# A change to a kernel

A Trainium2 kernel in raw Bass. Each change is traced through the code before it is run; then its result is given, and at the end why.

## The inputs

From the reference program:

~~~python
D_MODEL = 1024
BATCH = 1
SEQ = 512
DEPTH = 2
N_META = 16
NORM_EPS = 1e-6
SSM_D_INNER = 2 * D_MODEL
SSM_HEAD_DIM = 64
SSM_HEADS = SSM_D_INNER // SSM_HEAD_DIM
SSM_GROUPS = 4
SSM_HEADS_PER_GROUP = SSM_HEADS // SSM_GROUPS
SSM_STATE = 128
SSM_CONV = 4
SSM_CHUNK = 256
SSM_CONV_DIM = SSM_D_INNER + 2 * SSM_GROUPS * SSM_STATE
SSM_IN_DIM = SSM_D_INNER + SSM_CONV_DIM + SSM_HEADS
SB_HEAD_DIM = 64
SB_HEADS = D_MODEL // SB_HEAD_DIM
SB_WIDTH = SB_HEADS * SB_HEAD_DIM
SB_Q_BLOCK = 128
D_FF = 256 * ((8 * D_MODEL // 3 + 255) // 256)
FFN_CONV = 3
CHUNK = 64
LEFT_CHUNKS = 8
BAND = LEFT_CHUNKS + 1
ATTN_HEAD_DIM = 64
ATTN_HEADS = D_MODEL // ATTN_HEAD_DIM
MAX_REL = 256
DN_HEAD_DIM = 128
DN_HEADS = D_MODEL // DN_HEAD_DIM
DN_WIDTH = DN_HEADS * DN_HEAD_DIM
CONV_K = 4
D_FF_2 = 4 * D_MODEL
EPS = 1e-6
N_MIXERS = 2
N_ATTN_LAYERS = (DEPTH + 1) // 2
N_DN_LAYERS = DEPTH // 2
_drawn_inputs = setup_inputs
def setup_inputs(seed=0):
    out = dict(first_inputs(seed))
    for name, value in second_inputs(seed + 1).items():
        if name != "x":
            out[name + "_2"] = value
    return out
def setup_inputs(seed=0):
    import zlib
    import numpy as np
    out = dict(_drawn_inputs(seed))
    spreads = {}
    factors = {'kv_norm': 4.79,
     'sb_norm': 8.0,
     'ffn_norm': 2.884,
     'ffn_conv_b': 2.796,
     'attn_norm_2': 8.0,
     'attn_rel_bias_2': 4.111,
     'dn_norm_2': 3.619,
     'dn_head_norm_2': 6.276,
     'mlp_norm_2': 3.118,
     'final_norm_2': 2.872}
    for name, (base, spread) in spreads.items():
        noise = np.random.default_rng([zlib.crc32(name.encode()), seed]).standard_normal(out[name].shape)
        drawn = base * np.exp(spread * noise) if base else spread * noise
        out[name] = jnp.asarray(drawn.astype(out[name].dtype))
    for name, factor in factors.items():
        out[name] = (out[name] * factor).astype(out[name].dtype)
    return out
~~~

## The kernel

This version passes the check below. Parts that the changes do not touch are left out, as marked.

~~~python
from contextlib import ExitStack
import concourse.bass as bass
from concourse import mybir
F32 = mybir.dt.float32
F32R = mybir.dt.float32r
ACT = mybir.ActivationFunctionType
ALU = mybir.AluOpType
AX = mybir.AxisListType.X
P = 128
D = 1024
KT = D // P
META = 16
# ... lines 13 to 73 left out
def build_program(nc, slabs, params, x_in, rel_in, consts_in, out):
    ctx = ExitStack()
    with ctx:
        sems = {}
        def S(name):
            if name not in sems:
                sems[name] = ctx.enter_context(nc.semaphore(name))
            return sems[name]
# ... lines 82 to 129 left out
        ps = ctx.enter_context(nc.psum_tensor("ps", [P, 8, 512], F32))
# ... lines 131 to 141 left out
        def col(name, k=0, rows=slice(0, P)):
            return par[rows, PARAM_AT[name] + k:PARAM_AT[name] + k + 1]
# ... lines 144 to 157 left out
        def slab_hi(act, s, i=0):
            n = s + AHEAD
            act.wait_ge(S(f"w_loaded{n % RING}"), 16 * (n // RING + 1) + 16 * i)
            act.activation(w_high[:, n % RING, :], w_raw[:, n % RING, :], ACT.Copy).then_inc(S("w_hi"), 1)
        def slab_lo(dve, s, i=0):
            n = s + AHEAD
            dve.wait_ge(S("w_hi"), n + 1 + 4 * i)
            dve.tensor_tensor(w_low[:, n % RING, :], w_raw[:, n % RING, :],
                              w_high[:, n % RING, :].bitcast(F32), ALU.subtract).then_inc(S("w_lo"), 1)
# ... lines 167 to 216 left out
        def blocks_pe(pe, s, bank, hi, lo, b0, b1, k0, start, stop, T=LA):
# ... lines 218 to 267 left out
        def split_hi(act, n, xi, kt, gain, T, gk=0):
            sem, v = after_residual(n, kt)
            act.wait_ge(sem, v)
            act.activation(xh[:, kt, 0:T], hv(kt, T), ACT.Copy, scale=gain_col(gain, gk + kt))\
               .then_inc(S("x_hi"), 1)
        def split_lo(dve, xi, kt, gain, T, gk=0):
            dve.wait_ge(S("x_hi"), KT * xi + kt + 1)
            dve.scalar_tensor_tensor(xl[:, kt, 0:T], hv(kt, T), gain_col(gain, gk + kt),
                                     xh[:, kt, 0:T].bitcast(F32), ALU.mult, ALU.subtract).then_inc(S("x_lo"), 1)
# ... lines 277 to 309 left out
        def residual_act(act, name, T, n=None, split=None, join=False, first=0):
            s0, kgs = SLAB0[name], KGS[name]
            for u in range(KT):
# ... lines 313 to 322 left out
                elif n == 9:
# ... lines 324 to 329 left out
                    act.activation(hv(u, T), hv(u, T), ACT.Copy, scale=col("final_norm_2", u)).then_inc(S("y_gain"), 1)
# ... lines 331 to 375 left out
        def ffn_dve(dve, layer, n, split):
# ... lines 377 to 380 left out
            for r, k in enumerate(FFN_ROUNDS):
# ... lines 382 to 385 left out
                def hid_lo(q, i):
                    dve.wait_ge(S("mid_hi"), mid0 + q + 1 + 2 * i)
                    dve.tensor_tensor(tile_of(ml, q + 2 * i, TD), t1[:, q, 0:TD], tile_of(mh, q + 2 * i, TD).bitcast(F32),
                                      ALU.subtract).then_inc(S("mid_lo"), 1)
# ... lines 390 to 410 left out
        def ffn_act(act, layer, n, n_next, split):
# ... lines 412 to 415 left out
            for r, k in enumerate(FFN_ROUNDS):
# ... lines 417 to 421 left out
                def body(j, i):
# ... lines 423 to 429 left out
                    else:
                        act.wait_ge(S("hidden"), g0 + q + 1 + 2 * i)
                        act.activation(tile_of(mh, q + 2 * i, TD), t1[:, q, 0:TD], ACT.Copy).then_inc(S("mid_hi"), 1)
# ... lines 433 to 440 left out
        def mlp_dve(dve, layer, n, split):
            stats_dve(dve, n)
            for r in range(MT // KT):
                name = f"mlp{layer}_up{r}"
                mid0, u0 = MID0[f"mlp{layer}"] + KT * r, 32 * layer + KT * r
                def hid_lo(j, i):
                    dve.wait_ge(S("mid_hi"), mid0 + j + 1 + 4 * i)
                    dve.wait_ge(S("squared"), u0 + j + 1 + 4 * i)
                    dve.tensor_tensor(ml[:, bass.ds(j + 4 * i, 1), 0:SEQ].rearrange("p a t -> p (a t)"),
                                      t2[:, j % 2, 0:SEQ],
                                      mh[:, bass.ds(j + 4 * i, 1), 0:SEQ].rearrange("p a t -> p (a t)").bitcast(F32),
                                      ALU.subtract).then_inc(S("mid_lo"), 1)
# ... lines 453 to 524 left out
        def vtok_pe(pe, src, T, sem, base, first, bank=4):
# ... lines 526 to 535 left out
        def vtok_dve(dve, dst, T, first, bank=4):
# ... lines 537 to 603 left out
        def ssd_pe(pe):
# ... lines 605 to 640 left out
            def prep(g, k):
# ... lines 642 to 648 left out
                elif k == BT:
                    for c in range(3):
                        mm = pe.transpose(ps[:, b, P * c:P * c + P], bc_t[:, g, P * c:P * c + P], ident[:])
                elif k < U:
# ... lines 653 to 660 left out
            def y_pair(p):
# ... lines 662 to 667 left out
                both = [(64 * z, 64 * (e + z), 2 * p + z) for z in range(2)]
                for i in range(4):
                    for po, d, hh in both:
                        pe.matmul(ps[po:po + 64, Y_BANK, P * i:P * i + P], x_tok[:, g % 2, i, d:d + 64],
                                  dec[:, hh % 4, P * i:P * i + P], start=True, stop=True, skip_group_check=True)
                for po, d, hh in both:
                    pe.matmul(ps[po:po + 64, Y_BANK + 1, 0:META], x_tok[:, g % 2, 3, d:d + 64], ext[:, hh, :],
                              start=True, stop=False, skip_group_check=True)
                for po, d, hh in both:
# ... lines 677 to 756 left out
        def ssd_act(act):
# ... lines 758 to 788 left out
            def pick_pair(p):
                op = act.activation(pick2[:, p % 2, :].rearrange("p (a n) -> p a n", a=2),
                                    pick_r[:, 2 * p:2 * p + 2].rearrange("p (a o) -> p a o", o=1).to_broadcast((P, 2, 64)),
                                    ACT.Copy)
# ... lines 793 to 809 left out
            def group_hi(g, f):
                t = 4 * g + f
                act.wait_ge(S("hg_full"), t + 1)
                act.activation(hg_hi[:, t, :], X[:, t, :], ACT.Copy).then_inc(S("hg_hi"), 1)
            def take_prep(g, k):
# ... lines 815 to 818 left out
                elif k == BT:
                    dst, src = bc_t[:, g, 0:3 * P], ps[:, b, 0:3 * P]
                elif k < U:
# ... lines 822 to 825 left out
                act.activation(dst, src, ACT.Copy).then_inc(S("ssd_prep_taken"), 1)
# ... lines 827 to 834 left out
            for j in range(XT):
                if j:
                    slab_hi(act, Z0 + j)
                if j == 2:
# ... lines 839 to 841 left out
                    for rows, k in ((R32, 0), (R_LO, SSM_HEADS), (R_NONE, 0)):
                        act.activation(pick_r[rows, :], ident[rows, k:k + SSM_HEADS], ACT.Copy)
                    act.activation(sel_r[:], ident, ACT.Copy).then_inc(S("ssd_split"), 1)
                if j == 7:
                    act.wait_ge(S("ssd_scan"), 1)
                    act.activation(a_two[R2, :], a_rows[R2, :], ACT.Copy)
# ... lines 848 to 900 left out
        def ssd_dve(dve):
# ... lines 902 to 915 left out
            def decay_rows():
# ... lines 917 to 929 left out
                dve.tensor_scalar(later_r[:], causal, 1.0, BIG, ALU.subtract, ALU.mult).then_inc(S("ssd_split"), 1)
# ... lines 931 to 937 left out
            def source():
                dve.wait_ge(S("ssd_split"), 3)
                dve.tensor_tensor(source_rows, a_rows[R32, :], ln_rows, ALU.subtract)
                dve.tensor_tensor(a_two[R_LO, :], a_rows[R_LO, :], a_two[R_LO, :].bitcast(F32), ALU.subtract)\
                   .then_inc(S("ssd_split"), 1)
            def tokens():
# ... lines 944 to 950 left out
                dve.tensor_tensor(w_tok[:].rearrange("p c h -> p (c h)"), ps[:, 6, 160:256],
                                  a_tok[:, 0:3, :].rearrange("p c h -> p (c h)"), ALU.subtract)
                for t, n, i in ((ext, P, 3), (corner, META, 4)):
                    dve.tensor_tensor(t[0:n, :, :], ps[0:n, 5, :].rearrange("p (h t) -> p h t", h=SSM_HEADS),
                                      a_tok[0:n, i, :].rearrange("p (h o) -> p h o", o=1)
                                      .to_broadcast((n, SSM_HEADS, META)), ALU.subtract)
# ... lines 957 to 1006 left out
            def group_lo(g, f):
                t = 4 * g + f
                dve.wait_ge(S("hg_hi"), t + 1)
                dve.tensor_tensor(hg_lo[:, t, :], X[:, t, :], hg_hi[:, t, :].bitcast(F32),
                                  ALU.subtract).then_inc(S("hg_lo"), 1)
# ... lines 1012 to 1067 left out
            for w in range(SSM_HEADS - FIRST_OUT, 4 * KT):
# ... lines 1069 to 1074 left out
                elif w == 19:
# ... lines 1076 to 1079 left out
                elif w == 20:
                    group_lo(last, 2)
                    group_lo(last, 3)
                elif w > 3 * KT:
# ... lines 1084 to 1156 left out
        def sb_pe(pe):
            gemm(pe, "k", xh, xl, LA, ready=(S("x_lo"), 16), norm=2)
            def v_half(f, half, bank):
                s = SV + 2 * f
                if half == 0:
# ... lines 1162 to 1164 left out
                    elif f > 1:
# ... lines 1166 to 1287 left out
        def sb_act(act):
            stats_act(act, 2, LA)
            for j in range(KT):
# ... lines 1291 to 1295 left out
                act.activation(mh[:, j, :], h[:, j, :], ACT.Copy, scale=col("sb_norm", j)).then_inc(S("x_hi"), 1)
# ... lines 1297 to 1323 left out
            def softplus_hi(hh):
                if hh:
                    act.wait_ge(S("sb_sums"), 3 * hh)
                for k in range(3):
                    act.wait_ge(S("sb_masked"), 3 * hh + k + 1)
                    for high, o, e, part in SP_SPLIT:
                        if part == k:
                            op = act.activation(high, sp_t[:, hh % 2, o:e], ACT.Copy)
                    op.then_inc(S("sb_sp_hi"), 1)
            def out_hi(hh):
                po, b0 = 64 * (hh % 2), sb_base(hh)
                act.wait_ge(S("sb_values"), hh + 1)
                for bk, c, l0, m in O_PIECES:
                    op = act.activation(o_hi[po:po + 64, hh // 2, l0:l0 + m], ps[po:po + 64, b0 + bk, c:c + m], ACT.Copy)
                op.then_inc(S("sb_o_hi"), 1)
            act.activation(tri_r[:], neg_tri, ACT.Copy).then_inc(S("sb_tri"), 1)
# ... lines 1340 to 1354 left out
        def sb_dve(dve):
            stats_dve(dve, 2)
            for j in range(KT):
# ... lines 1358 to 1360 left out
                dve.scalar_tensor_tensor(ml[:, j, :], h[:, j, :], col("sb_norm", j), mh[:, j, :].bitcast(F32),
                                         ALU.mult, ALU.subtract).then_inc(S("x_lo"), 1)
# ... lines 1363 to 1392 left out
            def softplus_lo(hh):
                for k in range(3):
# ... lines 1395 to 1397 left out
                    for high, o, e, part in SP_SPLIT:
                        if part == k:
                            op = dve.tensor_tensor(sp_lo[:, hh % 2, o:e], sp_t[:, hh % 2, o:e], high.bitcast(F32), ALU.subtract)
                    op.then_inc(S("sb_sp_lo"), 1)
            def out_lo(hh):
                po, b0 = 64 * (hh % 2), sb_base(hh)
                dve.wait_ge(S("sb_o_hi"), hh + 1)
                for bk, c, l0, m in O_PIECES:
                    op = dve.tensor_tensor(o_lo[po:po + 64, hh // 2, l0:l0 + m], ps[po:po + 64, b0 + bk, c:c + m],
                                           o_hi[po:po + 64, hh // 2, l0:l0 + m].bitcast(F32), ALU.subtract)
# ... lines 1408 to 1430 left out
            for hh in range(NH):
# ... lines 1432 to 1442 left out
                elif hh % 2:
# ... lines 1444 to 1547 left out
        def rel_pe(pe):
# ... lines 1549 to 1632 left out
            for hh in range(NH):
                if hh + 1 < NH:
                    scores(hh + 1)
                for k in range(3):
# ... lines 1637 to 1643 left out
                    elif k == 1:
# ... lines 1645 to 1648 left out
                        elif hh % 2:
# ... lines 1650 to 1653 left out
        def rel_act(act):
# ... lines 1655 to 1664 left out
            def take_t(hh):
# ... lines 1666 to 1668 left out
                act.activation(probT[:, hh % 2, 0:512], ps[:, 3, :], ACT.Copy).then_inc(S("rel_ta"), 1)
            def out_hi(p):
                act.wait_ge(S("rel_values"), p + 1)
                act.activation(mh[:, p, 0:SEQ], ps[:, O_BANK, :], ACT.Copy).then_inc(S("rel_o_hi"), 1)
# ... lines 1673 to 1690 left out
        def rel_dve(dve):
            slab_lo(dve, SR)
            join_dve(dve)
            def take_unit(n):
# ... lines 1695 to 1699 left out
                elif kind == 1:
# ... lines 1701 to 1742 left out
            def out_lo(p):
                dve.wait_ge(S("rel_o_hi"), p + 1)
                dve.tensor_tensor(ml[:, p, 0:SEQ], ps[:, O_BANK, :], mh[:, p, 0:SEQ].bitcast(F32),
                                  ALU.subtract).then_inc(S("rel_o"), 1)
# ... lines 1747 to 1770 left out
            for hh in range(NH):
# ... lines 1772 to 1787 left out
                elif hh % 2:
# ... lines 1789 to 1806 left out
        CH = 4
        take = scratch("dn_", A0, A_SIZE)
        k_tok = take("k_tok", CH, D)
        big = [take(f"big{i}", CH, P) for i in range(8)]
        t1a = [sb(f"dn_t{i}", CH, P, at=at) for i, at in enumerate(
            [T1_AT, T1_AT + 2048, T2_AT, T2_AT + 2048, PAD_AT, PAD_AT + 2048, CACC_AT, CACC_AT + 2048])]
        take_c = scratch("dnc_", C0, C_SIZE)
        big += t1a + [take_c("c0", CH, P), take_c("c1", CH, P)]
# ... lines 1815 to 1818 left out
        gc_tok = take_b("gc_tok", CH, DH)
        be_tok = take_b("be_tok", CH, DH)
        nbe_tok = take_b("nbe_tok", CH, DH)
        glast = [take_b(f"glast{z}", CH) for z in range(2)]
        eglast = [take_b(f"eglast{z}", CH) for z in range(2)]
        kfac = [take_b(f"kfac{z}", CH) for z in range(2)]
        dneg = take_b("dneg", 1)
        KB, QG, BV, DM, LT, PM, XM, XTM, KD = range(9)
# ... lines 1827 to 1847 left out
        HALF_P = P // 2
        DN_TOP, DN_LOW = slice(0, HALF_P), slice(HALF_P, P)
        DN_PARTS = 2
        DN_CP = CH // DN_PARTS
        DN_STEP = 2 // DN_PARTS
        def dn_packed(t, q, rows=slice(0, P)):
            return t[rows, DN_CP * q:DN_CP * q + DN_CP, 0:HALF_P]
        def dn_packed_bank(bank, q, rows=slice(0, P)):
            return ps[rows, bank, HALF_P * DN_CP * q:HALF_P * DN_CP * (q + 1)].rearrange("p (a b) -> p a b", b=HALF_P)
        def dn_turn_bank(b0, q):
            return b0 + (2 if DN_PARTS == 1 else 2 * q)
        dn_ident = levels[:, 6, 0:HALF_P]
        def dn_over_chunks(m):
            return m.rearrange("p (o n) -> p o n", o=1).to_broadcast((P, CH, HALF_P))
        def dn_pe(pe):
# ... lines 1863 to 1869 left out
            def after_z(j):
# ... lines 1871 to 1880 left out
                    to_tokens(lambda f: v_tmp[:, f, :], j - 1, 1, 2)
                elif j == 5:
                    pe.wait_ge(S("vtok_taken"), 4)
                    pe.wait_ge(S("dn_scan"), CH)
                    pe.wait_ge(S("dn_softplus"), 5)
                    for c in range(CH):
                        pe.transpose(ps[:, 1, 8 * c:8 * c + 8], g_rows[R8, P * c:P * c + P], ident[R8, R8])
                    for c in range(CH):
                        mm = pe.transpose(ps[:, 3, 8 * c:8 * c + 8], ab_t[RB, P * c:P * c + P], ident[RB, RB])
                    mm.then_inc(S("dn_rows_t"), 1)
                elif j == 6:
                    pe.wait_ge(S("dn_tok"), 2)
                    pe.wait_ge(S("l2_done"), 8)
                    to_tokens(lambda f: X[:, 8 + f, :], 0, *K_BANKS[0])
                elif j == 7:
                    pe.wait_ge(S("l2_ln"), 16)
                    for i in (1, 3, 2):
                        if i == 3:
                            pe.wait_ge(S("k_tokens"), 1)
                        to_tokens(lambda f: X[:, 8 + f, :], i, *K_BANKS[i])
            gemm(pe, "dn_z", xh, xl, SEQ, between=after_z)
            pe.wait_ge(S("tile_taken"), tiles_out("dn_z"))
            pe.wait_ge(S("l2_done"), 16)
            pe.wait_ge(S("k_tokens"), 2)
            def out_sums(pr):
                for z in range(2):
                    pe.wait_ge(S("dn_osq"), 2 * pr + z + 1)
                    pe.wait_ge(S("dn_kb"), min(2 * pr + 2 + z + 1, DH))
                    pe.matmul(ps[:, 4 * z + 1, :], ones[:, 0:P], osq[z][:, 0:SEQ], start=True, stop=True)\
                      .then_inc(S("dn_osum"), 1)
            for pr in range(DH // 2):
                both = [(z, 2 * pr + z, 4 * z, buf[z]) for z in range(2)]
                for z, hh, b0, w in both:
                    if pr:
                        pe.wait_ge(S("dn_vnew"), 8 * (pr - 1) + 6 + z + 1)
                    elif z:
                        pe.wait_ge(S("vtok_taken"), 6)
                    pe.matmul(ps[:, b0, :], ident[R8, hh:hh + 1].to_broadcast((DH, P)), g_rows[R8, 0:SEQ],
                              start=True, stop=True)
                    pe.matmul(ps[:, b0 + 1, :], ident[RB, 32 + hh:33 + hh].to_broadcast((DH, P)), ab_t[RB, 0:SEQ],
                              start=True, stop=True).then_inc(S("dn_bc"), 1)
                for z, hh, b0, w in both:
                    pe.wait_ge(S("dn_kb"), hh + 1)
                    if pr:
                        pe.wait_ge(S("dn_oraw"), hh - 1)
                        pe.wait_ge(S("dn_state"), 6 * (pr - 1) + 4 + z + 1)
                    for c in range(CH):
                        pe.matmul(ps[:, b0 + 2, P * c:P * c + P], kc(hh, c), w[KB][:, c, :], start=True, stop=True)
                    for c in range(CH):
                        mm = pe.matmul(ps[:, b0 + 3, P * c:P * c + P], kc(hh, c), X[:, hh, P * c:P * c + P],
                                       start=True, stop=True)
                    mm.then_inc(S("dn_kk"), 1)
                def dn_turn(bank, c, a):
                    for r in (DN_TOP, DN_LOW):
                        mm = pe.matmul(ps[r, bank, HALF_P * c:HALF_P * c + HALF_P], a[r, c, 0:HALF_P], ident[r, r],
                                       start=True, stop=True, skip_group_check=True)
                    return mm
                def dn_block(bank, c, a, b):
                    for r in (DN_TOP, DN_LOW):
                        mm = pe.matmul(ps[r, bank, HALF_P * c:HALF_P * c + HALF_P], a[r, c, 0:HALF_P], b[r, c, 0:HALF_P],
                                       start=True, stop=True, skip_group_check=True)
                    return mm
                for z, hh, b0, w in both:
                    pe.wait_ge(S("dn_l0"), hh + 1)
                    for c in range(CH):
                        mm = dn_turn(b0 + 2, c, w[KB])
                    mm.then_inc(S("dn_pw"), 2)
                    if z == 0 and pr:
                        out_sums(pr - 1)
                for k in range(1, 6):
                    for z, hh, b0, w in both:
                        if k == 1:
                            pe.wait_ge(S("dn_glast"), hh + 1)
                        pe.wait_ge(S("dn_lk"), 10 * pr + 2 * (k - 1) + z + 1)
                        for q in range(DN_PARTS):
                            pe.wait_ge(S("dn_xm"), 24 * pr + 4 * (k - 1) + 2 * z + DN_STEP * (q + 1))
                            for c in range(DN_CP * q, DN_CP * q + DN_CP):
# ... lines 1958 to 1971 stand in the diff
                            pe.wait_ge(S("dn_xt"), 28 * pr + 4 * k + 2 * z + DN_STEP * (q + 1))
                            for c in range(DN_CP * q, DN_CP * q + DN_CP):
                                mm = dn_turn(dn_turn_bank(b0, q), c, w[XTM])
                            mm.then_inc(S("dn_pt"), DN_STEP)
                for z, hh, b0, w in both:
                    for q in range(DN_PARTS):
                        pe.wait_ge(S("dn_xm"), 24 * pr + 20 + 2 * z + DN_STEP * (q + 1))
                        for c in range(DN_CP * q, DN_CP * q + DN_CP):
                            mm = pe.matmul(ps[DN_LOW, b0 + 2 * q, HALF_P * c:HALF_P * c + HALF_P], w[LT][DN_TOP, c, HALF_P:P], w[XM][DN_TOP, c, 0:HALF_P],
                                           start=True, stop=True, skip_group_check=True)
                        mm.then_inc(S("dn_pw"), DN_STEP)
                for z, hh, b0, w in both:
# ... lines 1984 to 1990 stand in the diff
                    if c:
                        for z, hh, b0, w in both:
                            pe.wait_ge(S("dn_state"), 6 * pr + 2 * (c - 1) + z + 1)
                            pe.matmul(ps[:, b0, 0:P], kc(hh, c), state[z][:], start=True, stop=True).then_inc(S("dn_ks"), 1)
                        for z, hh, b0, w in both:
                            pe.matmul(ps[:, b0 + 2, P * c:P * c + P], state[z][:], w[QG][:, c, :], start=True, stop=False)
                    for z, hh, b0, w in both:
                        if c:
                            pe.wait_ge(S("dn_resid"), 6 * pr + 2 * (c - 1) + z + 1)
                        else:
                            pe.wait_ge(S("dn_xt"), 28 * pr + 24 + 2 * z + 2)
                            pe.wait_ge(S("dn_prep"), hh + 1)
                        src = resid[z] if c else w[BV][:, 0, :]
                        pe.matmul(ps[:, b0 + 1, 0:P], w[XTM][DN_TOP, c, :], src[DN_TOP, :], start=True, stop=False, skip_group_check=True)
                        pe.matmul(ps[DN_LOW, b0 + 1, 0:P], w[XTM][DN_LOW, c, 0:HALF_P], src[DN_LOW, :],
                                  start=False, stop=True, skip_group_check=True).then_inc(S("dn_vp"), 1)
                    for z, hh, b0, w in both if c < CH - 1 else ():
                        pe.wait_ge(S("dn_vnew"), 8 * pr + 2 * c + z + 1)
                        pe.matmul(ps[:, b0 + 3, 0:P], w[KD][:, c, :], vnew[z][:], start=True, stop=True).then_inc(S("dn_sp"), 1)
                    for z, hh, b0, w in both:
                        pe.wait_ge(S("dn_vnew"), 8 * pr + 2 * c + z + 1)
                        mm = pe.matmul(ps[:, b0 + 2, P * c:P * c + P], vnew[z][:], w[PM][:, c, :], start=c == 0, stop=True)
                        if c == CH - 1:
                            mm.then_inc(S("dn_sp"), 1)
            out_sums(DH // 2 - 1)
            pe.wait_ge(S("dn_oln"), DH)
            pe.wait_ge(S("dn_o"), 1)
            gemm(pe, "dn_out", mh, ml, SEQ, ready=(S("dn_o"), 0))
        def dn_act(act):
            stats_act(act, 7, SEQ)
            slabs_act(act, "ab")
            slab_hi(act, SLAB0["dn_qk"])
            conv_stage_act(act, "dn_qk", 24, None, CONV0["dn_in"], SEQ, lambda k: tile_of(X, k, SEQ))
            def values_body(j):
                slab_hi(act, SLAB0["dn_v"] + j + 1)
                if 1 <= j:
                    l2_square(act, j - 1)
                act.wait_ge(S("conv"), CONV0["dn_in"] + 64 + 4 * (j + 1))
                act.activation(v_tmp[:, j, 0:SEQ], cacc[:, j % 2, 0:SEQ], ACT.Silu).then_inc(S("conv_used"), 1)
            for j in range(KT):
                values_body(j)
            def l2_factors(g):
                for u in range(4 * g, 4 * g + 4):
                    act.wait_ge(S("l2_sum"), u + 1)
                    act.activation(l2_buf[u % NL2], ps[:, 4 + u % 4, :], ACT.Ln, bias=eps_col[:]).then_inc(S("l2_ln"), 1)
                for u in range(4 * g, 4 * g + 4):
                    act.wait_ge(S("l2_ln"), u + 1)
                    act.activation(l2_buf[u % NL2], l2_buf[u % NL2], ACT.Exp, scale=-0.5).then_inc(S("l2_r"), 1)
            sem = S("dn_softplus")
            for j in range(KT):
                if j:
                    slab_hi(act, SLAB0["dn_z"] + j)
                if j == 0:
                    act.preload_act_table_set("natural_log_exp_and_others")
                    softplus_act(act, sem, 0, ab_t[R8, 0:SEQ], col("dn_dt_bias_2", 0, R8), row_buf[0], row_buf[1])
                    act.activation(dneg[R8, :], col("dn_a_log_2", 0, R8), ACT.Exp).then_inc(sem, 1)
                    act.activation(ab_t[RB, 0:SEQ], ab_t[RB, 0:SEQ], ACT.Sigmoid).then_inc(sem, 1)
                elif j in (2, 3, 5, 6):
                    if j == 2:
                        act.preload_act_table_set("natural_log_exp_and_others")
                    l2_factors((2, 3, 5, 6).index(j))
            act.wait_ge(S("dn_tok"), 1)
            act.activation(nbe_tok[:].rearrange("p a b -> p (a b)"), gc_tok[:].rearrange("p a b -> p (a b)"),
                           ACT.Exp).then_inc(sem, 1)
            def z_gates():
                for j in range(KT):
                    act.wait_ge(S("tile_taken"), taken("dn_z", j, 0))
                    act.activation(zd_t[:, j, 0:SEQ], zd_t[:, j, 0:SEQ], ACT.Silu).then_inc(S("dn_z_silu"), 1)
                act.preload_act_table_set("natural_log_exp_and_others")
            act.wait_ge(S("slab_done"), SLAB0["dn_out"])
            for i, n in ((0, 5), (3, 7)):
                act.wait_ge(S("vtok_ready"), n)
                act.activation(k_tok[:, i, 0:SEQ], ps[:, K_BANKS[i][0], :], ACT.Copy)
                act.activation(k_tok[:, i, SEQ:2 * SEQ], ps[:, K_BANKS[i][0] + K_BANKS[i][1], :], ACT.Copy)\
                   .then_inc(S("k_tokens"), 1)
            def out_squares(pr):
                for z in range(2):
                    act.wait_ge(S("dn_sp"), 8 * pr + 6 + z + 1)
                    act.activation(osq[z][:, 0:SEQ], ps[:, 4 * z + 2, :], ACT.Square).then_inc(S("dn_osq"), 1)
            def out_factors(pr):
                for z in range(2):
                    act.wait_ge(S("dn_osum"), 2 * pr + z + 1)
                    act.activation(osq[z][:, 0:SEQ], ps[:, 4 * z + 1, :], ACT.Ln, scale=1.0 / P,
                                   bias=eps_col[:]).then_inc(S("dn_oln"), 1)
                for z in range(2):
                    act.wait_ge(S("dn_oln"), 2 * pr + z + 1)
                    act.activation(osq[z][:, 0:SEQ], osq[z][:, 0:SEQ], ACT.Exp, scale=-0.5).then_inc(S("dn_ors"), 1)
            def out_hi(pr):
                for z in range(2):
                    hh = 2 * pr + z
                    act.wait_ge(S("dn_ofull"), 2 * hh + 2)
                    act.activation(mh[:, hh, 0:SEQ], zd_t[:, hh, 0:SEQ], ACT.Copy).then_inc(S("dn_o_hi"), 1)
            for pr in range(DH // 2):
                both = [(z, 2 * pr + z, 4 * z, buf[z]) for z in range(2)]
                for z, hh, b0, w in both:
                    act.wait_ge(S("dn_bc"), hh + 1)
                    for c in range(CH):
                        op = act.activation(w[DM][:, c, :], ps[:, b0, P * c:P * c + P], ACT.Relu, scale=-1.0,
                                            bias=gc_tok[:, c, hh:hh + 1])
                    op.then_inc(S("dn_dm"), 1)
                    act.wait_ge(S("dn_dm"), hh + 1)
                    act.activation(w[DM][:], w[DM][:], ACT.Exp, scale=-1.0).then_inc(S("dn_edm"), 1)
                for z, hh, b0, w in both:
                    act.activation(w[QG][:].rearrange("p a b -> p (a b)"), ps[:, b0, :], ACT.Exp).then_inc(S("dn_egc"), 1)
                    act.activation(glast[z][:], ps[:, b0, P - 1:SEQ:P], ACT.Copy).then_inc(S("dn_glast"), 1)
                    act.wait_ge(S("dn_glast"), hh + 1)
                    for c in range(CH):
                        act.activation(kfac[z][:, c:c + 1], gc_tok[:, c, hh:hh + 1], ACT.Exp, scale=-1.0,
                                       bias=glast[z][:, c:c + 1])
                    if pr:
                        act.wait_ge(S("dn_state"), 6 * (pr - 1) + 4 + z + 1)
                    act.activation(eglast[z][:], glast[z][:], ACT.Exp).then_inc(S("dn_kf"), 1)
                if pr:
# ... lines 2104 to 2115 stand in the diff
                        for c in range(CH):
                            op = act.activation(buf[z][BV][:, c, :], B[:, c, P * (2 * pr + z):P * (2 * pr + z) + P], ACT.Copy,
                                                scale=be_tok[:, c, 2 * pr + z:2 * pr + z + 1])
                        op.then_inc(S("dn_bv"), 1)
                    elif k in (4, 5):
                        if k == 5 and pr:
                            out_hi(pr - 1)
                        act.wait_ge(S("k_tokens"), 2)
                        act.wait_ge(S("vtok_taken"), 6)
                        for c in range(CH):
                            op = act.activation(buf[z][KD][:, c, :], k_tok[:, c, P * (2 * pr + z):P * (2 * pr + z) + P], ACT.Copy,
                                                scale=kfac[z][:, c:c + 1])
                        op.then_inc(S("dn_prep"), 1)
                if pr == 0:
                    z_gates()
                out_squares(pr)
            out_factors(DH // 2 - 1)
            out_hi(DH // 2 - 1)
            residual_act(act, "dn_out", SEQ, 8, (8, "mlp_norm_2", KT))
        def dn_dve(dve):
            stats_dve(dve, 7)
            dve.wait_ge(S("levels_loaded"), 16)
            dve.tensor_copy(levels[DN_LOW, 0:6, DN_TOP], levels[DN_LOW, 0:6, DN_LOW]).then_inc(S("levels_loaded"), 1)
            for r in (DN_TOP, DN_LOW):
                dve.tensor_copy(dn_ident[r, :], ident[r, r]).then_inc(S("levels_loaded"), 1)
            dve.memset(pad[:, :, 0:3], 0.0)
            slab_lo(dve, SLAB0["ab"])
            dve.wait_ge(S("stat_ready"), 7)
            dve.wait_ge(S("sumsq"), 7 * 7)
            take_scaled(dve, "ab", 0, 0, ab_t[:, 0:SEQ], SEQ)
            conv_stage_dve(dve, "dn_qk", 24, "dn_conv_w_2", CONV0["dn_in"], SEQ)
            conv_stage_dve(dve, "dn_v", 40, "dn_conv_w_2", CONV0["dn_in"] + 64, SEQ)
            sem = S("dn_rows")
            def decay_rows():
                softplus_dve(dve, sem, 0, S("dn_softplus"), 3, ab_t[R8, 0:SEQ], col("dn_dt_bias_2", 0, R8), *row_buf)
                dve.wait_ge(S("dn_softplus"), 4)
                dve.tensor_scalar(dneg[R8, :], dneg[R8, :], -1.0, None, ALU.mult).then_inc(sem, 1)
                dve.wait_ge(sem, 10)
                dve.tensor_scalar(row_buf[3], row_buf[4], dneg[R8, :], None, ALU.mult).then_inc(sem, 1)
                dve.wait_ge(sem, 11)
                for c in range(CH):
                    dve.tensor_tensor_scan(g_rows[R8, P * c:P * c + P], ones[R8, 0:P], row_buf[3][:, P * c:P * c + P], 0.0,
                                           ALU.mult, ALU.add).then_inc(S("dn_scan"), 1)
            def l2_apply(g):
                for u in range(4 * g, 4 * g + 4):
                    t = l2_tile(u)
                    dve.wait_ge(S("l2_r"), u + 1)
                    dve.scalar_tensor_tensor(X[:, t, 0:SEQ], X[:, t, 0:SEQ], P ** -0.5 if t < 8 else 1.0,
                                             l2_buf[u % NL2], ALU.mult, ALU.mult).then_inc(S("l2_done"), 1)
            def take_tokens(dst, i, n, bank, step):
                dve.wait_ge(S("vtok_ready"), n + 1)
                dve.tensor_copy(dst[:, i, 0:SEQ], ps[:, bank, :])
                dve.tensor_copy(dst[:, i, SEQ:2 * SEQ], ps[:, bank + step, :]).then_inc(S("vtok_taken"), 1)
            lows_begin(dve, "dn_z")
            for j in range(KT):
                take_scaled(dve, "dn_z", j, 0, zd_t[:, j, 0:SEQ], SEQ)
                if j == 7:
                    dve.wait_ge(S("slab_done"), SLAB0["dn_out"])
                    take_tokens(k_tok, 1, 5, *K_BANKS[1])
                    take_tokens(k_tok, 2, 7, *K_BANKS[2])
                slab_lo(dve, SLAB0["dn_z"] + j)
                if 1 <= j <= 4:
                    take_tokens(B, j - 1, j - 1, 1, 2)
                if j == 1:
                    decay_rows()
                if j == 5:
                    dve.wait_ge(S("dn_rows_t"), 1)
                    dve.tensor_copy(gc_tok[:].rearrange("p a b -> p (a b)"), ps[:, 1, 0:32]).then_inc(S("dn_tok"), 1)
                    dve.tensor_copy(be_tok[:].rearrange("p a b -> p (a b)"), ps[:, 3, 0:32]).then_inc(S("dn_tok"), 1)
                if j in (3, 4):
                    l2_apply(j - 3)
                elif j == 6:
                    l2_apply(2)
                    l2_apply(3)
            dve.wait_ge(S("dn_softplus"), 6)
            dve.wait_ge(S("dn_tok"), 2)
            dve.scalar_tensor_tensor(nbe_tok[:].rearrange("p a b -> p (a b)"), nbe_tok[:].rearrange("p a b -> p (a b)"),
                                     -1.0, be_tok[:].rearrange("p a b -> p (a b)"), ALU.mult, ALU.mult)\
               .then_inc(S("dn_nbe"), 1)
            dve.wait_ge(S("dn_nbe"), 1)
            def norm_out(hh):
                o, g = v_tmp[:, hh, 0:SEQ], zd_t[:, hh, 0:SEQ]
                dve.wait_ge(S("dn_ors"), hh + 1)
                dve.wait_ge(S("dn_oraw"), hh + 1)
                dve.scalar_tensor_tensor(o, o, col("dn_head_norm_2"), osq[hh % 2][:, 0:SEQ],
                                         ALU.mult, ALU.mult).then_inc(S("dn_ofull"), 1)
                dve.wait_ge(S("dn_ofull"), 2 * hh + 1)
                if hh == 0:
                    dve.wait_ge(S("dn_z_silu"), 8)
                dve.tensor_tensor(g, o, g, ALU.mult).then_inc(S("dn_ofull"), 1)
            def out_lo(pr):
                for z in range(2):
                    hh = 2 * pr + z
                    dve.wait_ge(S("dn_o_hi"), hh + 1)
                    dve.tensor_tensor(ml[:, hh, 0:SEQ], zd_t[:, hh, 0:SEQ], mh[:, hh, 0:SEQ].bitcast(F32),
                                      ALU.subtract).then_inc(S("dn_o"), 1)
            for pr in range(DH // 2):
                both = [(z, 2 * pr + z, 4 * z, buf[z]) for z in range(2)]
                for z, hh, b0, w in both:
                    dve.wait_ge(S("dn_bc"), hh + 1)
                    dve.tensor_tensor(w[KB][:].rearrange("p a b -> p (a b)"), X[:, 8 + hh, 0:SEQ], ps[:, b0 + 1, :],
                                      ALU.mult).then_inc(S("dn_kb"), 1)
                def first_update(z, hh, b0, w):
                    dve.wait_ge(S("dn_l0"), hh + 1)
                    dve.tensor_tensor(w[XTM][:, :, DN_TOP], dn_over_chunks(dn_ident), w[KB][:, :, DN_TOP], ALU.subtract)\
                       .then_inc(S("dn_xt"), 2)
                def untransposed(z, hh, b0, w):
                    dve.wait_ge(S("dn_pw"), 28 * pr + 2 * z + 2)
                    dve.tensor_tensor(w[XM][:, :, DN_TOP], dn_over_chunks(dn_ident),
                                      ps[:, b0 + 2, 0:HALF_P * CH].rearrange("p (a b) -> p a b", b=HALF_P), ALU.subtract)\
                       .then_inc(S("dn_xm"), 2)
                for z, hh, b0, w in both:
                    dve.wait_ge(S("dn_kk"), hh + 1)
                    dve.wait_ge(S("dn_mask"), hh + 1)
                    kk = ps[:, b0 + 2, :].rearrange("p (a b) -> p a b", a=CH)
                    dve.tensor_tensor(w[LT][DN_TOP, :, :], kk[DN_TOP, :, :], w[DM][DN_TOP, :, :], ALU.mult).then_inc(S("dn_lt"), 1)
                    dve.tensor_tensor(w[LT][DN_LOW, :, DN_TOP], kk[DN_LOW, :, DN_LOW], w[DM][DN_LOW, :, DN_LOW], ALU.mult).then_inc(S("dn_lt"), 1)
                    if z:
                        untransposed(*both[0])
                    dve.wait_ge(S("dn_lt"), 2 * hh + 2)
                    dve.tensor_tensor(w[KB][:, :, DN_TOP], w[LT][:, :, DN_TOP], dn_over_chunks(levels[:, 0, DN_TOP]), ALU.mult)\
# ... lines 2237 to 2245 stand in the diff
                    dve.tensor_tensor(q, q, X[:, hh, 0:SEQ], ALU.mult)
                for k in range(1, 7):
                    for z, hh, b0, w in both:
                        for q in range(DN_PARTS):
# ... lines 2250 to 2256 stand in the diff
                            op.then_inc(S("dn_xt"), DN_STEP)
                    for z, hh, b0, w in both if k < 6 else ():
                        for q in range(DN_PARTS):
# ... lines 2260 to 2265 stand in the diff
                        norm_out(2 * pr - 5 + k)
                    elif k == 5 and pr:
                        out_lo(pr - 1)
                for c in range(CH):
                    if c:
                        for z, hh, b0, w in both:
                            dve.wait_ge(S("dn_ks"), 6 * pr + 2 * (c - 1) + z + 1)
                            dve.scalar_tensor_tensor(resid[z][:], ps[:, b0, 0:P], nbe_tok[:, c, hh:hh + 1], w[BV][:, c, :],
                                                     ALU.mult, ALU.add).then_inc(S("dn_resid"), 1)
                    for z, hh, b0, w in both:
                        dve.wait_ge(S("dn_vp"), 8 * pr + 2 * c + z + 1)
                        dve.tensor_copy(vnew[z][:], ps[:, b0 + 1, 0:P]).then_inc(S("dn_vnew"), 1)
                    for z, hh, b0, w in both if c < CH - 1 else ():
                        dve.wait_ge(S("dn_sp"), 8 * pr + 2 * c + z + 1)
                        if c:
                            dve.wait_ge(S("dn_state"), 6 * pr + 2 * (c - 1) + z + 1)
                            op = dve.scalar_tensor_tensor(state[z][:], state[z][:], eglast[z][:, c:c + 1], ps[:, b0 + 3, 0:P],
                                                          ALU.mult, ALU.add)
                        else:
                            op = dve.tensor_copy(state[z][:], ps[:, b0 + 3, 0:P])
                        op.then_inc(S("dn_state"), 1)
                for z, hh, b0, w in both:
                    dve.wait_ge(S("dn_osq"), hh + 1)
                    dve.tensor_copy(v_tmp[:, hh, 0:SEQ], ps[:, b0 + 2, :]).then_inc(S("dn_oraw"), 1)
            norm_out(DH - 2)
            norm_out(DH - 1)
            out_lo(DH // 2 - 1)
            residual_dve(dve, "dn_out", SEQ, (8, "mlp_norm_2", KT))
        def dn_pool(pool):
            lows_pool(pool, "dn_qk")
            lows_begin(pool, "dn_v")
            for j in range(2):
                slab_lo(pool, SLAB0["dn_v"] + j)
            for j in range(2, KT):
                slab_lo(pool, SLAB0["dn_v"] + j)
            pool.wait_ge(S("l2_sq"), N_EARLY)
            pool.wait_ge(S("conv_used"), 2 + 48)
            for u in range(N_EARLY, 16):
                if u >= NL2:
                    pool.wait_ge(S("l2_done"), u - NL2 + 1)
                pool.tensor_tensor(l2_buf[u % NL2], X[:, l2_tile(u), 0:SEQ], X[:, l2_tile(u), 0:SEQ], ALU.mult)\
                    .then_inc(S("l2_sq"), 1)
            pool.wait_ge(S("levels_loaded"), 19)
            for pr in range(DH // 2):
                both = [(z, 2 * pr + z, 4 * z, buf[z]) for z in range(2)]
                for z, hh, b0, w in both:
                    pool.wait_ge(S("dn_edm"), hh + 1)
                    pool.affine_select(out=w[DM][:], in_=w[DM][:], compare_op=ALU.is_ge, fill=0.0, base=0,
                                       pattern=[[0, CH], [1, P]], channel_multiplier=-1).then_inc(S("dn_mask"), 1)
                for k in range(1, 6):
                    for z, hh, b0, w in both:
                        pool.wait_ge(S("dn_pw"), 28 * pr + 4 * (k - 1) + 2 * z + 2)
                        if k == 1:
                            pool.wait_ge(S("dn_xt"), 28 * pr + 2 * z + 2)
                        pool.tensor_tensor(w[KB][:, :, DN_TOP], w[LT][:, :, DN_TOP], dn_over_chunks(levels[:, k, DN_TOP]), ALU.mult)\
                            .then_inc(S("dn_lk"), 1)
            stats_pool(pool, 8, SEQ)
        def ffn_parts(layer, n, xi, n_next, split):
            def pool(e):
                lows_pool(e, f"ffn{layer}_up0")
                stats_pool(e, n_next, SEQ if layer else LA)
            def tensor(e):
                ffn_pe(e, layer, n, xi)
            return (tensor, lambda e: ffn_dve(e, layer, n, split), lambda e: ffn_act(e, layer, n, n_next, split), pool)
        def mlp_parts(layer, n, xi, n_next, split):
            def pool(e):
                stats_pool(e, n_next, SEQ)
            def tensor(e):
                mlp_pe(e, layer, n, xi)
                if n_next == 9:
                    stats_pe(e, n_next, SEQ)
            return (tensor, lambda e: mlp_dve(e, layer, n, split), lambda e: mlp_act(e, layer, n, n_next, split), pool)
        Y_ON_POOL = (5, 6, 7)
        def finish(eng, tiles, sem):
            eng.wait_ge(S("rstd_ready"), stat_no(9) + 1)
            eng.wait_ge(S("y_gain"), KT)
# ... lines 2342 to 2347 left out
        nothing = lambda e: None
# ... lines 2349 to 2536 left out
~~~

## The check

Each version is built for the chip and then run in the instruction-level simulator with its race detector on. The run must end, and the outputs must be finite and agree with the reference within bounds. A version can fail by a data race, a semaphore race, a deadlock, NaN or inf, wrong values, a read of memory that it has not written, or a refusal by the build. The simulator fills memory that was never written with NaN and refuses most reads of bytes that still belong to an earlier tile.

## Change 1, to the kernel above

~~~diff
--- before.py
+++ after.py
@@ -1958,14 +1958,14 @@
                                 mm = dn_block(b0 + 2 * q, c, w[KB], w[XM])
                             mm.then_inc(S("dn_pw"), DN_STEP)
                     for z, hh, b0, w in both:
-                        if k == 1:
-                            if pr:
-                                pe.wait_ge(S("dn_oln"), 2 * pr - 2 + z + 1)
+                        if k == 1 and pr:
+                            pe.wait_ge(S("dn_oln"), 2 * pr - 2 + z + 1)
+                        if k == 2:
                             pe.wait_ge(S("dn_pm"), hh + 1)
                         for q in range(DN_PARTS):
                             pe.wait_ge(S("dn_w"), 24 * pr + 4 * (k - 1) + 2 * z + DN_STEP * (q + 1))
                             for c in range(DN_CP * q, DN_CP * q + DN_CP):
-                                mm = dn_block(b0 + 1 + 2 * q, c, w[DM], w[XTM])
+                                mm = dn_block(b0 + 1 + (2 * q if k > 1 else 0), c, w[KB][:, :, DN_LOW], w[XTM])
                             mm.then_inc(S("dn_px"), DN_STEP)
                     for z, hh, b0, w in both:
                         for q in range(DN_PARTS):
@@ -1984,7 +1984,7 @@
                     for q in range(DN_PARTS):
                         pe.wait_ge(S("dn_w"), 24 * pr + 20 + 2 * z + DN_STEP * (q + 1))
                         for c in range(DN_CP * q, DN_CP * q + DN_CP):
-                            mm = pe.matmul(ps[DN_TOP, b0 + 1 + 2 * q, HALF_P * c:HALF_P * c + HALF_P], w[DM][DN_LOW, c, 0:HALF_P], w[XTM][DN_LOW, c, 0:HALF_P],
+                            mm = pe.matmul(ps[DN_TOP, b0 + 1 + 2 * q, HALF_P * c:HALF_P * c + HALF_P], w[KB][DN_LOW, c, HALF_P:P], w[XTM][DN_LOW, c, 0:HALF_P],
                                            start=True, stop=True, skip_group_check=True)
                         mm.then_inc(S("dn_px"), DN_STEP)
                 for c in range(CH):
@@ -2104,12 +2104,10 @@
                     out_factors(pr - 1)
                 for k in range(1, 7):
                     for z, hh, b0, w in both:
-                        if k == 1:
-                            act.wait_ge(S("dn_pm"), hh + 1)
                         rows = DN_LOW if k == 6 else slice(0, P)
                         for q in range(DN_PARTS):
                             act.wait_ge(S("dn_pw"), 28 * pr + 4 * k + 2 * z + DN_STEP * (q + 1))
-                            act.activation(dn_packed(w[DM], q, rows), dn_packed_bank(b0 + 2 * q, q, rows), ACT.Copy)\
+                            act.activation(w[KB][rows, DN_CP * q:DN_CP * q + DN_CP, DN_LOW], dn_packed_bank(b0 + 2 * q, q, rows), ACT.Copy)\
                                .then_inc(S("dn_w"), DN_STEP)
                     z = k % 2
                     if k in (2, 3):
@@ -2237,9 +2235,6 @@
                        .then_inc(S("dn_l0"), 1)
                     first_update(z, hh, b0, w)
                 untransposed(*both[1])
-                for z, hh, b0, w in both:
-                    dve.tensor_tensor(w[PM][:], ps[:, b0 + 3, :].rearrange("p (a b) -> p a b", a=CH), w[DM][:],
-                                      ALU.mult).then_inc(S("dn_pm"), 1)
                 def queries(z, hh, b0, w):
                     dve.wait_ge(S("dn_egc"), hh + 1)
                     q = w[QG][:].rearrange("p a b -> p (a b)")
@@ -2250,7 +2245,7 @@
                             dve.wait_ge(S("dn_px"), 24 * pr + 4 * (k - 1) + 2 * z + DN_STEP * (q + 1))
                             if k < 6:
                                 v = dn_packed(w[XTM], q)
-                                op = dve.tensor_tensor(v, v, dn_packed_bank(b0 + 1 + 2 * q, q), ALU.subtract)
+                                op = dve.tensor_tensor(v, v, dn_packed_bank(b0 + 1 + (2 * q if k > 1 else 0), q), ALU.subtract)
                             else:
                                 op = dve.tensor_scalar(w[XTM][DN_TOP, DN_CP * q:DN_CP * q + DN_CP, DN_LOW], dn_packed_bank(b0 + 1 + 2 * q, q, DN_TOP),
                                                        -1.0, None, ALU.mult)
@@ -2260,6 +2255,10 @@
                             dve.wait_ge(S("dn_pt"), 20 * pr + 4 * (k - 1) + 2 * z + DN_STEP * (q + 1))
                             dve.tensor_copy(dn_packed(w[XM], q), dn_packed_bank(dn_turn_bank(b0, q), q)).then_inc(S("dn_xm"), DN_STEP)
                     if k == 1:
+                        for z, hh, b0, w in both:
+                            dve.tensor_tensor(w[PM][:], ps[:, b0 + 3, :].rearrange("p (a b) -> p a b", a=CH), w[DM][:],
+                                              ALU.mult).then_inc(S("dn_pm"), 1)
+                    elif k == 2:
                         queries(*both[0])
                         queries(*both[1])
                     elif k in (3, 4) and pr:
~~~

### Trace

1. The hunks, in order.
- Hunk 1 (PE): the `dn_pm` wait moves from k=1 to k=2. At k=1 both halves q write bank `b0 + 1`. The stationary operand becomes `w[KB][:, :, DN_LOW]` in place of `w[DM]`.
- Hunk 2 (PE): the final `dn_px` matmul takes `w[KB][DN_LOW, c, HALF_P:P]`.
- Hunk 3 (Act): the k=1 wait on `dn_pm` goes, and the copy of the `dn_pw` banks lands in columns 64 to 127 of each KB chunk.
- Hunk 4 (DVE): the PM product leaves its place before the k loop.
- Hunk 5 (DVE): the k=1 subtract reads bank `b0 + 1` for both q.
- Hunk 6 (DVE): the PM product comes after the k=1 trips, and `queries` moves to k=2.

2. Is anything still using KB's upper columns when Act first writes them? DVE writes the whole of KB, then increments `dn_kb`. PE reads `w[KB][:, c, :]` for c=0..3 and increments `dn_kk` on the later group. The `dn_lt`, `dn_l0` and `dn_pw` chain follows. Act at pr=0, k=1, z=0, q=0 waits `dn_pw >= 4+0+1 = 5`. That increment sits on a PE matmul behind the `dn_kk` readers, and the TensorE page says matmuls start and complete in program order. `dn_turn(b0 + 2, c, w[KB])` reads only `a[r, c, 0:HALF_P]`, the lower columns. The bytes are free when Act arrives.

3. Does Act overwrite KB's upper half while the previous level reads it? At k=2, q=0, z=0, Act waits `dn_pw >= 9`, set by the k=2 `dn_block(b0 + 2 * q, c, w[KB], w[XM])`. That stands behind all k=1 `dn_px` matmuls on PE. For k=6 the wait is `dn_pw >= 25`, behind the k=5 readers, and it writes rows DN_LOW only. The final matmul reads DN_LOW rows, columns 64 to 127, which match. Ordered.

4. Do Pool and Act meet in KB? Pool writes `w[KB][:, :, DN_TOP]`, columns 0 to 63 of each 128. Act writes columns 64 to 127. The element sets are disjoint, although the rows interleave. For the next pair, DVE rewrites all of KB after having waited for the k=6 `dn_px`, whose matmuls were KB's last readers. No shared byte is found.

5. Operands: `w[KB][:, :, DN_LOW]` is a [128, 4, 64] view, and `a[r, c, 0:HALF_P]` takes 64 rows by 64 columns from it. It starts at partition 0 or 64, as its moving operand `b[r, c, 0:HALF_P]` does. KB is already a matmul operand elsewhere. The dtypes of the `buf` tiles are in lines left out, so no claim is made on them.

6. Is the delayed PM product still fed by intact data? It reads bank `b0 + 3` and `w[DM]`. `dn_kk` filled b0+3. At k=1 PE writes b0 and b0+2 for `dn_pw`, b0+1 for `dn_px`, and b0 and b0+2 for the turns. The first writer of b0+3 is `dn_px` at k=2, q=1, behind `pe.wait_ge(S("dn_pm"), hh + 1)`. DM is no longer written by the Act copy, and DVE had waited `dn_mask` before the LT products. The next pair's DM write follows `dn_bc`, which PE issues after its `dn_pm` wait. PM is sound.

7. Does the moved wait close a cycle? DVE reaches PM once the k=1 `dn_px` and `dn_pt` have come. PE produces those without `dn_pm`. At k=2 PE issues `dn_pw` and then waits for `dn_pm`; DVE has everything that PM needs. `queries` needs only `dn_egc`, and DVE does it before its k=3 work, ahead of the scan's QG reads. Levels k=3 and k=4 keep `norm_out` in the elif chain. No deadlock.

8. Bank b0+1 at pr>0: `out_sums(pr - 1)` writes it and Act reads it with Ln. `pe.wait_ge(S("dn_oln"), 2 * pr - 2 + z + 1)` still stands at k=1, ahead of the write. That is closed.

9. What separates the two halves within bank b0+1 at k=1? Take pr=0, z=0, bank 1.
- PE, q=0: waits `dn_w >= 1`, writes c=0 and 1, columns 0 to 127, on rows 0 to 63 and 64 to 127, then `dn_px` becomes 1.
- PE, q=1: waits `dn_w >= 2`, writes c=2 and 3, columns 128 to 255, in the same bank and all four quadrants, then `dn_px` becomes 2.
- DVE, q=0: waits `dn_px >= 0 + 0 + 0 + 1 = 1`, then reads `dn_packed_bank(b0 + 1 + 0, 0)`, bank 1, columns 0 to 127, all 128 partitions.

The DVE read may therefore start once q=0's matmuls end. The question is what holds PE's q=1 matmuls away from it. Their only wait is `dn_w >= 2`, which comes from Act's second copy. Act waits only for `dn_pw >= 6`, which PE has already issued before any `dn_px`. Nothing on PE's side waits for DVE's q=0 subtract; its `dn_xt` increment is awaited only at the later turn. In the other direction, DVE's q=0 read does not wait for `dn_px` 2.

10. So a TensorE write and a VectorE read are unordered in one bank and the same quadrants. The columns are disjoint, but the Trainium skill's PSUM page says that a different address in the same bank and quadrant still collides, and that the guard must be by bank and quadrant. In the former code q=1 went to b0+3, and at k>1 it still does. The same arrangement arises for z=1 in bank 5 and in each of the four pairs.

11. Does z interleaving hide it? PE goes q=0 then q=1 for one z without other work between, and DVE serves z=0, q=0 first. At that point DVE is likely waiting on this semaphore, so its read falls right beside PE's q=1 matmuls. The overlap is likely in time, and the order is missing on every schedule.

12. Weighing: the KB reuse, the deferred PM and the moved waits all close. The values would come out right if no collision happened, since columns are disjoint. The fault met first is the k=1 `dn_px` bank sharing, a PSUM bank conflict between PE's q=1 write and DVE's q=0 read of bank b0+1. The forecast is a race report.

Verdict before the run: it fails with a data race (chance of passing: 7 in 100).

### Result

The version failed with a data race.

~~~text
PsumBankConflict: PSUM bank conflict (core 0): DVE READ(ps) and the earlier PE WRITE(ps) both use PSUM bank 1, partitions 0-31, and nothing orders them: the earlier instruction is PE instruction #14622 and engine DVE is only synchronized with PE instructions through #14619.
Prior Instruction I-23409 :  PE Matmult out=[dt.float32@ps_set+704:[[4096, 64], [1, 64]]] in=[dt.float32@dn_big7_126_set+384:[[512, 64], [1, 64]], dt.float32@dn_big0_119_set+448:[[512, 64], [1, 64]]] start_tensor_calc=True stop_tensor_calc=True tile_size=(64, 64) tile_position=(0, 0) 
Current Instruction I-10192 : DVE TensorTensor wait:S[dn_px]>=1 out=[dt.float32@dn_big7_126_set:[[512, 128], [128, 2], [1, 64]]] in=[dt.float32@dn_big7_126_set:[[512, 128], [128, 2], [1, 64]], dt.float32@ps_set+512:[[4096, 128], [1, 128]]] op=AluOpType.subtract  update:S[dn_xt]++1
~~~

## Trying a fix

Step 9 found it: PE's unordered I-23409 is q=1, c=2, start 704, bank 1; DVE's I-10192 reads from 512 after `dn_px` >= 1. DVE needs both k=1 halves finished first; raising its wait keeps b0+3 free for the deferred PM.

~~~diff
--- before.py
+++ after.py
@@ -2243,5 +2243,5 @@
                     for z, hh, b0, w in both:
                         for q in range(DN_PARTS):
-                            dve.wait_ge(S("dn_px"), 24 * pr + 4 * (k - 1) + 2 * z + DN_STEP * (q + 1))
+                            dve.wait_ge(S("dn_px"), 24 * pr + 4 * (k - 1) + 2 * z + (DN_STEP * (q + 1) if k > 1 else 2))
                             if k < 6:
                                 v = dn_packed(w[XTM], q)
~~~

At k=1 each z now waits for its second `dn_px` increment, so both PE halves precede either DVE read, in bank 1 and bank 5. PE issues both halves without any `dn_xt` of the k=1 subtracts, so no cycle appears, and the turn still waits for both subtracts before later writes to b0+1. The remaining risk is a second hidden fault in the reuse of KB or the deferred PM; their printed orderings close, so passing is likely. Chance of passing: 88 in 100.

The patched version passed the check.

The run confirms in the simulator that the longer wait closes the conflict; the patched version was not run on a chip. One number in the try is false: "q=1, c=2, start 704" should be c=3, since 704 = 512 + 64 * 3. The patch cures the fault and keeps the whole change. It gives up, at k=1, the overlap of DVE's q=0 subtract with PE's q=1 matmuls. The line serves both z and all pairs.

## Why change 1 failed

The deciding rule is the PSUM page's in the Trainium skill: guard by bank and quadrant, not by address. Before the change, q=1 used a bank of its own, so the first half's wait was enough. That page measures overlapping accesses of this kind on trn2 as `PSUM_COLLISION` with wrong reads, so a chip would be harmed whenever the accesses coincide; this kernel on a chip is not run.

The trace in hindsight. Step 9 decided it, and step 10 supplied the bank and quadrant rule. Recounted, the values 5, 9 and 25 for `dn_pw`, and 1 and 2 for `dn_px`, stand. The failure confirms the missing order for pair 0, z=0; the same in bank 5 and later pairs follows from the code and was not reported by a run. The pass of the patched version bears out, for the simulator, the KB upper-half reuse, the late PM product and the moved `dn_pm` wait in steps 2 to 7, though no run tested one of them alone. Step 5 left the dtypes to unseen lines, and step 11's closeness in time is an estimate.

To carry over. When two halves that used separate PSUM banks are moved into one, check that the other engine's read of the first half and the write of the second are ordered, one way or the other, wherever they share a quadrant, even where their columns are disjoint.
